# A change to a kernel

A Trainium2 kernel in raw Bass. Each change is traced through the code before it is run; then its result is given, and at the end why.

## The inputs

From the reference program:

~~~python
D_MODEL = 1024
BATCH = 1
SEQ = 256
DEPTH = 2
MEM_TOKENS = 256
HEAD_DIM = 64
MIX_WIDTH = D_MODEL
MEM_HEADS = 4
MEM_WIDTH = MEM_HEADS * HEAD_DIM
MAIN_WIDTH = MIX_WIDTH - MEM_WIDTH
S5_GROUP_DIM = 16
S5_GROUPS = MAIN_WIDTH // S5_GROUP_DIM
S5_STATE = 64
S5_DT_MIN = 0.001
S5_DT_MAX = 0.1
MOBA_HEADS = MAIN_WIDTH // HEAD_DIM
MOBA_KV_HEADS = 4
MOBA_GROUP = MOBA_HEADS // MOBA_KV_HEADS
KV_WIDTH = MOBA_KV_HEADS * HEAD_DIM
MOBA_BLOCK = 256
MOBA_TOP_BLOCKS = 3
MOBA_Q_CHUNK = 16
D_FF_DENSE = 256 * ((8 * D_MODEL // 3 + 255) // 256)
N_EXPERTS = 8
TOP_K = 2
D_FF_EXPERT = 7 * D_MODEL // 2
N_A_LAYERS = DEPTH // 2
RMS_EPS = 1e-6
NEG_INF = -1e30
kernel_name = "yoco_s5_moba_mem_moe_trunk"
~~~

The reference program's inputs, by name, type and shape:

~~~text
x: float32 [1, 256, 1024]
mem: float32 [1, 256, 1024]
l0_mix_norm: float32 [1024]
l0_w_in: float32 [1024, 1024]
l0_s5_lam_re: float32 [48, 64]
l0_s5_lam_im: float32 [48, 64]
l0_s5_log_dt: float32 [48]
l0_s5_b_re: float32 [48, 64, 16]
l0_s5_b_im: float32 [48, 64, 16]
l0_s5_c_re: float32 [48, 16, 64]
l0_s5_c_im: float32 [48, 16, 64]
l0_s5_d: float32 [768]
l0_s5_w_glu: float32 [768, 768]
l0_s5_b_glu: float32 [768]
l0_mem_norm: float32 [1024]
l0_w_mem_k: float32 [1024, 256]
l0_w_mem_v: float32 [1024, 256]
l0_mem_q_gain: float32 [64]
l0_mem_k_gain: float32 [64]
l0_w_out: float32 [1024, 1024]
l0_ffn_norm: float32 [1024]
l0_ffn_w_gate: float32 [1024, 2816]
l0_ffn_w_up: float32 [1024, 2816]
l0_ffn_w_down: float32 [2816, 1024]
kv_norm: float32 [1024]
kv_w_k: float32 [1024, 256]
kv_w_v: float32 [1024, 256]
kv_k_gain: float32 [64]
l1_mix_norm: float32 [1024]
l1_w_in: float32 [1024, 1024]
l1_moba_q_gain: float32 [64]
l1_mem_norm: float32 [1024]
l1_w_mem_k: float32 [1024, 256]
l1_w_mem_v: float32 [1024, 256]
l1_mem_q_gain: float32 [64]
l1_mem_k_gain: float32 [64]
l1_w_out: float32 [1024, 1024]
l1_ffn_norm: float32 [1024]
l1_moe_router: float32 [1024, 8]
l1_moe_w_gate: float32 [8, 1024, 3584]
l1_moe_w_up: float32 [8, 1024, 3584]
l1_moe_w_down: float32 [8, 3584, 1024]
~~~

## The kernel

This version passes the check below. Parts that the changes do not touch are left out, as marked.

~~~python
import math
import numpy as np
import concourse.bass as bass
from concourse import mybir
from contextlib import ExitStack
P = 128
T = 256
TM = T // P
D = 1024
KT = D // P
HD = 64
GROUPS, GDIM, NSTATE = 48, 16, 64
# ... lines 13 to 16 left out
NE, FFE = 8, 3584
CAP = 128
PASSES = -(-T // CAP)
NC_E = FFE // 512
EPS = 1e-6
SCALE = HD ** -0.5
NEG = -1e30
SLOT = 4096
# ... lines 25 to 31 stand in the diff
    fp, f32r, i32 = mybir.dt.float32, mybir.dt.float32r, mybir.dt.int32
    ALU, ACT, AX = mybir.AluOpType, mybir.ActivationFunctionType, mybir.AxisListType
    ctx = ExitStack()
    with ctx:
        ctx.enter_context(nc.allow_non_contiguous_dma(reason="short head gain vectors"))
        sems = {}
        def S(name):
            if name not in sems:
                sems[name] = ctx.enter_context(nc.semaphore(name))
            return sems[name]
        BASE, RING_END, END = -(-nc.sbuf_base // 64) * 64, NSLOT * SLOT, 53200
        ring = nc.alloc_sbuf_tensor_at("ring", [P, RING_END], fp, offset=BASE)
        work = nc.alloc_sbuf_tensor_at("work", [P, END - RING_END], fp, offset=BASE + 4 * RING_END)
        PS = [ctx.enter_context(nc.psum_tensor(f"bank{b}", [P, 512], fp)) for b in range(8)]
        def at(off, *shape, rows=P, row0=0):
            n = int(np.prod(shape))
            assert off >= RING_END or off + n <= RING_END
            v = ring[row0:row0 + rows, off:off + n] if off < RING_END else work[row0:row0 + rows, off - RING_END:off - RING_END + n]
            if len(shape) == 2:
                v = v.rearrange("p (a b) -> p a b", a=shape[0])
            if len(shape) == 3:
                v = v.rearrange("p (a b c) -> p a b c", a=shape[0], b=shape[1])
            return v
        def cut(off, end):
            cur = [off]
            def take(*shape, rows=P):
                n = int(np.prod(shape))
                v = at(cur[0], *shape, rows=rows)
                cur[0] += n
                assert cur[0] <= end, (cur[0], end)
                return v
            return take
        XS = at(28672, TM, D)
        HS0 = 30720
        HS = at(HS0, TM, D)
        HT0 = 32768
        HT = at(HT0, KT, T)
        CT0 = 34816
        CT = at(CT0, KT, T)
        A0, B0, C0 = 36864, 43008, 49152
        take_c = cut(C0, 53200)
# ... lines 73 to 75 left out
        iota = take_c(CAP)
# ... lines 77 to 89 left out
        ROUT = take_c(KT, NE)
        flag = take_c(1).bitcast(i32)
# ... lines 92 to 97 left out
        Ug = at(HT0, GROUPS, CHUNKS)
        VX = at(CT0, 2, PAIRS, CHUNKS)
        stp = at(HT0 + 1536, 2, 2, PAIRS)
        sq0 = at(CT0 + 1536, 512)
        CA = at(A0, 2, PAIRS, P)
        Wt = at(B0, 2, PAIRS, P)
        Kst = at(B0, PAIRS, P, rows=32)
        U4 = at(A0, STEPS, MAIN, rows=CHUNKS)
        U5 = at(A0, GROUPS, P, rows=CHUNKS, row0=CHUNKS)
        Ysb = at(B0, STEPS, PAIRS * GDIM, rows=64)
        Xbd = at(B0 + 3072, 2, PAIRS, 64)
        GT6 = at(32768, 6, T)
        misc = cut(8192, 12288)
# ... lines 111 to 116 left out
        tr = cut(18432, 24576)
# ... lines 118 to 124 left out
        assert 3000 + 1024 <= SLOT
        MEMR = at(CT0, TM, D)
        MT = [at(12288, KT, T), at(14336, KT, T)]
# ... lines 128 to 131 left out
        def hi_lo(name, off, *shape):
            return nc.alloc_sbuf_tensor_at(name, [P, *shape], f32r, offset=BASE + 4 * off)
        HTHL = hi_lo("ht_hl", HT0, 2, KT, T)
        FPART = hi_lo("fpart_hl", A0, NFP, 2, PART)
        HIDHL = hi_lo("hid_hl", B0, 2, 2, 4, T)
        SG0 = at(B0 + 4096, 4, T)
        HID0 = at(B0 + 5120, 4, T)
        PT1, KVR, VKV, kTkv = at(A0, 4, 2 * T), at(A0 + 2048, TM, 256), at(A0 + 2560, TM, 256), at(A0 + 3072, 4, T, rows=HD)
        TRI, ONES = at(A0 + 4096, P), at(A0 + 4224, P)
# ... lines 141 to 155 stand in the diff
        def mkrow(l, m):
            return MKR[:, 2 * l + m]
        M0_HEADS = [(h, kT[0][:, h], vM[0][:, :, h * HD:(h + 1) * HD], 6 + h // 2, h % 2) for h in range(4)]
        A1_HEADS = [(h, kTkv[:, h // 3], VKV[:, :, (h // 3) * HD:(h // 3 + 1) * HD], h // 2, h % 2) for h in range(12)] \
            + [(h, kT[1][:, h - 12], vM[1][:, :, (h - 12) * HD:(h - 11) * HD], h // 2, h % 2) for h in range(12, 16)]
        def cols(name, n0, n, kt=KT):
            return [(lambda s: s[:, 0:kt * n].rearrange("p (k n) -> p k n", k=kt),
                     w[name][:, n0:n0 + n].rearrange("(k p) n -> p k n", p=P))]
        def kv_pair(a, b):
            return [(lambda s: s[:, 0:2048].rearrange("p (k n) -> p k n", k=KT), w[a].rearrange("(k p) n -> p k n", p=P)),
                    (lambda s: s[:, 2048:4096].rearrange("p (k n) -> p k n", k=KT), w[b].rearrange("(k p) n -> p k n", p=P))]
        def rows_of(name, r0, r):
            return [(lambda s: s[:, 0:r // P * D].rearrange("p (k n) -> p k n", n=D),
                     w[name][r0:r0 + r, :].rearrange("(k p) n -> p k n", p=P))]
        FCH = [512] * 5 + [256]
# ... lines 171 to 185 left out
        def slot_of(n):
            return n % 2 if n < 6 else (n - 4) % NSLOT
        filled, need = [0] * NSLOT, []
# ... lines 189 to 191 left out
        items = [("g", 0), ("u", 0)]
        for c in range(1, NC_E):
            items += [("g", c), ("u", c), ("d", c - 1)]
        items += [("d", NC_E - 1)]
        NI = len(items)
        assert NI == 3 * NSLOT
        full = [S(f"slot_full{s}") for s in range(NSLOT)]
        def e_slot(q):
            return slot_of(NA + q)
        def e_need(q):
            s = e_slot(q)
            return filled[s] + 16 * (sum(e_slot(r) == s for r in range(q + 1)))
        bank_full = [S(f"bank_full{b}") for b in range(8)]
# ... lines 205 to 213 stand in the diff
                self.i, self.start = i, start
            def value(self, base, per):
                return self.i * per + (base - self.start * per)
            def count(self, name, k):
                pre, per = TALLY[name]
                return self.i * per + (pre + k)
            def weights(self, base):
                return self.i * (3 * 16) + base
        def unit(pe, key, b, turn=None):
# ... lines 223 to 229 left out
            return PS[b]
        def ready(ins, key):
            ins.then_inc(bank_full[units[key][0]], 1)
        def got(eng, key, turn=None):
            b, n = units[key]
            eng.wait_ge(bank_full[b], n + 1 if turn is None else turn.value(n + 1, PER[b]))
            return PS[b]
        def free(ins, key):
            ins.then_inc(bank_free[units[key][0]], 1)
# ... lines 239 to 250 stand in the diff
                got(eng, (key, "y", 1) if kind == "d" else (key, "gu", c, "gu".index(kind)), turn)
            else:
                eng.wait_ge(S("part_used"), turn.count("part_used", sum(r not in ends_bank for r in range(n + 1))))
        fparts, f_last = [], {}
        for name in NAMES:
            if name[0] in "gud" and name[1:].isdigit():
                c = int(name[1:])
                for j in range(KT * FCH[c] // PART):
# ... lines 259 to 270 left out
        def _(pe):
            mm = nc.tensor.matmul
            st = [0]
            def item(name):
                n = st[0]
                assert NAMES[n] == name, (NAMES[n], name)
                st[0] += 1
                pe.wait_ge(full[slot_of(n)], need[n])
                return at(slot_of(n) * SLOT, SLOT)
# ... lines 280 to 284 left out
            ready(transpose(p[:, 0:G_ROWS], grow, G_ROWS), "gT")
            for m in range(TM):
                pe.wait_ge(S(f"ld_x{m}"), 16)
            for q in range(4):
# ... lines 289 to 292 left out
                ready(last, ("xT0", q))
            def proj_half(name, src, tag, h, banks):
                s = item(name)
                for m in range(TM):
                    p = unit(pe, (tag, h, m), banks[2 * h + m])
                    for k in range(KT):
                        last = mm(p[:, :], lhsT=src[:, k, m * P:(m + 1) * P], rhs=s[:, k * 512:(k + 1) * 512],
                                  start=(k == 0), stop=(k == KT - 1))
                    ready(last, (tag, h, m))
# ... lines 302 to 310 left out
            for q in range(4):
# ... lines 312 to 315 left out
                ready(last, ("memT", q))
            for b, src, key in ((6, cm, "cm"), (7, pw, "pw")):
# ... lines 318 to 323 left out
                ready(last, "q_" + key)
            proj_half("win0b", HT, "win0", 1, (0, 1, 2, 3))
            pe.wait_ge(S("ld_c"), 64)
            for ri in range(2):
# ... lines 328 to 330 left out
                ready(last, ("cT", ri))
# ... lines 332 to 511 left out
            def three(p, xs, ws, start, stop, **kw):
                for q, (a, b) in enumerate(((0, 0), (1, 0), (0, 1))):
                    last = mm(p, lhsT=xs[a], rhs=ws[b], start=start and q == 0, stop=stop and q == 2, **kw)
                return last
            st[0] += len(f_last)
            for n, (kind, c, j) in enumerate(fparts):
# ... lines 518 to 520 left out
                if kind == "d" and j == 0:
                    pe.wait_ge(S("hid_lo"), c + 1)
                    if c == 0:
                        acc = [unit(pe, ("ffn", b), 4 + b) for b in range(4)]
                pe.wait_ge(S("f_lo"), n + 1)
                hl = FPART[:, n % NFP, 0], FPART[:, n % NFP, 1]
                if kind == "d":
                    for m in range(TM):
                        for b in range(2):
                            end = c == len(FCH) - 1 and j == nf - 1
# ... lines 531 to 534 left out
                else:
                    h, kpp = "gu".index(kind), PART // FCH[c]
                    for kk_ in range(kpp):
                        k = j * kpp + kk_
                        for f in range(nf):
                            o = kk_ * FCH[c] + f * P
                            last = three(hp[f][:, h * T:(h + 1) * T], [w_[:, o:o + P] for w_ in hl],
                                         [HTHL[:, x, k] for x in range(2)], h == 0 and k == 0, k == KT - 1,
                                         skip_group_check=True)
                            if h == 1 and k == KT - 1:
                                ready(last, ("h", c, f))
# ... lines 546 to 553 left out
            for m in range(TM):
# ... lines 555 to 557 left out
                ready(last, ("kvT", m))
# ... lines 559 to 561 left out
            for n in range(8):
# ... lines 563 to 567 left out
                ready(last, ("q1T", n))
# ... lines 569 to 590 left out
            for m in range(TM):
                for k in range(KT):
                    last = mm(p[:, m * NE:(m + 1) * NE], lhsT=HT[:, k, m * P:(m + 1) * P], rhs=ROUT[:, k],
                              start=(k == 0), stop=(k == KT - 1), skip_group_check=True)
            ready(last, "router")
# ... lines 596 to 598 left out
            for col, terms in ((0, ((TRI, 0),)), (1, ((ONES, 0), (TRI, 1))), (2, ((ONES, 0), (ONES, 1)))):
                for q, (mat, m) in enumerate(terms):
                    last = mm(p[:, col * NE:(col + 1) * NE], lhsT=mat, rhs=SEL[:, m],
                              start=(q == 0), stop=(q == len(terms) - 1), skip_group_check=True)
            ready(last, "place")
            y_base = [0, 0]
            def gather(turn, key):
                for b in range(2):
                    p = unit(pe, (key, "xg", b), 7 - b, turn)
                    for kk_ in range(4):
                        k = 4 * b + kk_
                        for m in range(TM):
                            last = mm(p[:, kk_ * CAP:(kk_ + 1) * CAP], lhsT=HS[:, m, k * P:(k + 1) * P],
                                      rhs=PICK[:, m], start=(kk_ == 0 and m == 0), stop=(m == TM - 1),
                                      skip_group_check=True)
                    ready(last, (key, "xg", b))
            def scatter(turn, key, bt, n, m):
                if n == 0 and m == 0:
                    for b in range(2):
                        pe.wait_ge(bank_free[4 + b], uses[4 + b] if bt is None else bt.value(y_base[b], 1))
                p = unit(pe, (key, "sc", n, m), 7, bt)
                ready(mm(p[:, :], lhsT=GATE[0:CAP, m * P:(m + 1) * P], rhs=YR[0:CAP, n * 512:(n + 1) * 512],
# ... lines 621 to 632 stand in the diff
                    for f in range(4):
                        last = transpose(p[:, f * CAP:(f + 1) * CAP], HID[0:CAP, f * P:(f + 1) * P], CAP)
                    ready(last, (key, "aT", c))
# ... lines 636 to 663 stand in the diff
                    if n in SC_AT:
                        scatter(turn, key, turn, *SC_AT[n])
                    if n in FLIP_AT:
                        flip(FLIP_AT[n])
                    if n == GT_AT:
                        pe.wait_ge(S("pgate"), turn.count("pgate", 1))
                        p2 = unit(pe, (key, "gt"), 7, turn)
                        for m in range(TM):
                            last = transpose(p2[0:CAP, m * P:(m + 1) * P], PG[:, m])
                        ready(last, (key, "gt"))
                    if n == XG_AT:
                        pe.wait_ge(S("pick"), turn.count("pick", 1))
                        gather(turn, key)
            pe.wait_ge(S("pick"), 1)
            pe.wait_ge(S("rows_f1"), TM)
            gather(None, "first")
            def passes(key, first, end):
                base = list(uses)
                y_base[:] = uses[4:6]
                with pe.Fori(first, end) as i:
                    expert(Turn(i, first), key)
                for b in range(8):
                    assert uses[b] - base[b] == PER[b], (b, uses[b] - base[b])
                    uses[b] = base[b] + PER[b] * (end - first)
                for n, m in SC_AT.values():
                    scatter(Turn(end, first), (key, "end"), None, n, m)
            passes("main", 0, NE)
            pe.wait_ge(S("flag"), 1)
            over = pe.value_load(flag[0:1, 0:1], min_val=0, max_val=1)
            with pe.If(over > 0):
                pe.wait_ge(S("gate_zero"), 1)
                passes("over", NE, PASSES * NE)
        @block.sync
        def _(sp):
            def used(n):
                if NAMES[n] in f_last:
                    f_free(sp, f_last[NAMES[n]])
                else:
# ... lines 702 to 708 stand in the diff
            for m in range(TM):
                sp.dma_start(XS[:, m], w["x"][0, m * P:(m + 1) * P, :]).then_inc(S(f"ld_x{m}"), 16)
            sp.wait_ge(S("ld_gains"), 16 * 8)
            def load(dst, src, sem):
                sp.dma_start(dst, src).then_inc(S(sem), 16)
            for n in range(NA):
# ... lines 715 to 718 left out
                else:
                    if n >= 6:
                        got(sp, ("yT", 2))
# ... lines 722 to 726 left out
                if n == 1:
                    for m in range(TM):
                        sp.dma_start(MEMR[:, m], w["mem"][0, m * P:(m + 1) * P, :]).then_inc(S(f"ld_mem{m}"), 16)
# ... lines 730 to 740 left out
                if NAMES[n] == "memkv1":
                    for h in range(2):
                        for m in range(TM):
                            read_out(sp, ("win0", h, m))
                    for s in range(STEPS):
                        for m in range(TM):
                            sp.dma_start(U4[m * 16:(m + 1) * 16, s], HS[s:P:STEPS, m, 0:MAIN]).then_inc(S(f"u_step{s}"), 16)
                if NAMES[n] == "glub":
                    sp.wait_ge(S("kst_d"), 1)
                    sp.wait_ge(S("tm_zero"), 1)
                    Tv = Tm.rearrange("p (g j) c -> p g j c", g=2)
                    for s in range(STEPS):
                        for g2 in range(2):
                            sp.dma_start(Tv[s * GDIM:(s + 1) * GDIM, g2, :, s * GDIM:P],
                                          Kst[g2 * GDIM:(g2 + 1) * GDIM, :, 0:P - s * GDIM]).then_inc(S("tm"), 16)
            def load_expert(e, q):
                kind, c = items[q]
                slot = at(e_slot(q) * SLOT, SLOT)
                if kind == "d":
                    src = w["l1_moe_w_down"][bass.ds(e, 1), c * 512:(c + 1) * 512, :].rearrange("e (k p) n -> p (e k) n", p=P)
                    sp.dma_start(slot.rearrange("p (k n) -> p k n", n=D), src).then_inc(full[e_slot(q)], 16)
                else:
# ... lines 763 to 769 stand in the diff
            def rest(turn, i, key):
                for q in range(NSLOT, NI):
                    e_used(turn, q - NSLOT, key)
                    load_expert(i % NE, q)
            def first_items(turn, i, lo, hi, key):
                for q in range(lo, hi):
                    e_used(turn, NI - NSLOT + q, key)
                    load_expert((i + 1) % NE, q)
            def passes(key, first, end):
                with sp.Fori(first, end - 1) as i:
                    rest(Turn(i, first), i, key)
                    first_items(Turn(i, first), i, 0, NSLOT, key)
                rest(Turn(end - 1, first), end - 1, key)
                first_items(Turn(end - 1, first), end - 1, 0, EARLY, key)
            passes("main", 0, NE)
            sp.wait_ge(S("flag"), 1)
            over = sp.value_load(flag[0:1, 0:1], min_val=0, max_val=1)
            with sp.If(over > 0):
                first_items(Turn(NE - 1, 0), NE - 1, EARLY, NSLOT, "main")
                passes("over", NE, PASSES * NE)
            sp.wait_ge(S("x_final"), 1)
            sp.dma_start(out[0].rearrange("(m p) n -> p m n", p=P), XS).then_inc(S("stored"), 16)
            sp.wait_ge(S("stored"), 16)
        @block.gpsimd
        def _(pool):
# ... lines 795 to 800 left out
            g.iota(iota, pattern=[[1, CAP]], base=0, channel_multiplier=0, allow_small_or_imprecise_dtypes=True).then_inc(S("iota"), 1)
# ... lines 802 to 810 left out
            root("x0", 2, ss[:, 2:4], rs[:, 2:4], D)
            root("mem", 2, ss[:, 0:2], rs[:, 0:2], D)
# ... lines 813 to 825 left out
            complex_sums(Wt, "w", 0, (ALU.subtract, ALU.add))
# ... lines 827 to 835 left out
            complex_sums(CA, "ca", 12, (ALU.add, ALU.subtract))
# ... lines 837 to 845 left out
            root("f0", 2, ss[:, 0:2], rs[:, 0:2], D)
            root("kv", 2, ss[:, 2:4], rs[:, 2:4], D)
# ... lines 848 to 851 left out
            g.affine_select(out=TRI, in_=TRI, compare_op=ALU.is_gt, fill=0.0, base=0,
                            pattern=[[1, P]], channel_multiplier=-1).then_inc(S("tri"), 1)
            g.affine_select(out=MSK, in_=MSK, compare_op=ALU.is_ge, fill=NEG, base=0,
                            pattern=[[-1, P]], channel_multiplier=1).then_inc(S("tri"), 1)
# ... lines 856 to 878 stand in the diff
            def load(dst, src, sem):
                act.dma_start(dst, src).then_inc(S(sem), 16)
            load(lam_r.rearrange("j (g p) -> j g p", g=2), w["l0_s5_lam_re"].rearrange("(g j) p -> j g p", g=2), "ld_lam")
            load(lam_i.rearrange("j (g p) -> j g p", g=2), w["l0_s5_lam_im"].rearrange("(g j) p -> j g p", g=2), "ld_lam")
# ... lines 883 to 887 left out
            def square(src, tag, col, ld=None):
                for m in range(TM):
                    if ld:
                        act.wait_ge(S(f"{ld}{m}"), 16)
                    ac((at(12288, TM, D) if src is MEMR else HS)[:, m], src[:, m], ACT.Square,
                       accum_out=ss[:, col + m:col + m + 1]).then_inc(S("ss_" + tag), 1)
            def scale_rows(src, tag, col, done):
                act.wait_ge(S("rs_" + tag), 1)
                for m in range(TM):
                    ac(HS[:, m], src[:, m], ACT.Copy, scale=rs[:, col + m:col + m + 1]).then_inc(S(done), 1)
# ... lines 898 to 907 left out
            free(ac(gT, p[:, 0:G_ROWS], ACT.Copy), "gT")
            read_out(act, "gT")
            def gains_out(key, q, outs):
                p = got(act, (key, q))
                for dst, row in outs:
                    for a in range(2):
                        k = 2 * q + a
                        last = ac(dst[:, k], p[:, a * T:(a + 1) * T], ACT.Copy, scale=gT[:, row + k:row + k + 1])
                free(last, (key, q))
# ... lines 917 to 919 left out
            def kv_out(tag, col, rows, vals):
                for m in range(TM):
                    p = got(act, (tag, m))
                    ac(rows(m), p[:, 0:256], ACT.Copy, scale=rs[:, col + m:col + m + 1])
                    free(ac(vals(m), p[:, 256:512], ACT.Copy, scale=rs[:, col + m:col + m + 1]), (tag, m))
            act.wait_ge(S("rs_mem"), 1)
            act.wait_ge(S("rs_x0"), 1)
            def win0_out(h):
                for m in range(TM):
                    p = got(act, ("win0", h, m))
                    free(ac(HS[:, m, h * 512:(h + 1) * 512], p[:, :], ACT.Copy, scale=rs[:, 2 + m:3 + m]), ("win0", h, m))
# ... lines 931 to 934 left out
            for ri in range(2):
                p = got(act, ("cT", ri))
                free(ac(cT[:, ri], p[:, 0:PAIRS * GDIM], ACT.Copy, scale=1.0 if ri == 0 else -1.0), ("cT", ri))
            for s in range(0, STEPS, 2):
                act.wait_ge(S(f"u_step{s}"), 32)
                ac(U5[:, :, s * GDIM:(s + 1) * GDIM], U4[:, s].rearrange("p (g i) -> p g i", i=GDIM), ACT.Copy).then_inc(S("u5_act"), 1)
            kv_out("mkv0", 0, lambda m: mkrow(0, m), lambda m: vM[0][:, m])
            for n in range(3):
                p = got(act, ("Ug", n))
                free(ac(Ug[:, n * 16:(n + 1) * 16], p[:, :].rearrange("p (a c) -> p a c", a=16), ACT.Copy), ("Ug", n))
            kv_out("mkv1", 0, lambda m: mkrow(1, m), lambda m: vM[1][:, m])
            for n in range(12):
                p = got(act, ("Bm", n))
                ri, jq = n // 6, n % 6
                free(ac(Bm[:, ri, jq * 4:jq * 4 + 4], p[:, :].rearrange("p (a c) -> p a c", a=4), ACT.Copy), ("Bm", n))
            for n in range(3):
# ... lines 951 to 953 left out
                free(ac(dst, src, ACT.Copy), ("V", n))
            for jq in range(6):
                p = got(act, ("K", jq))
                free(ac(Kst[:, jq * 4:jq * 4 + 4], p[0:32, :].rearrange("p (a c) -> p a c", a=4), ACT.Copy), ("K", jq))
# ... lines 958 to 968 left out
            for g2 in range(2):
                ac(Xbd[g2 * 64:(g2 + 1) * 64, 1, :, g2 * 32 + 1:g2 * 32 + 32], VX[g2 * 64:(g2 + 1) * 64, 1, :, 0:31],
                   ACT.Copy).then_inc(S("xbd"), 1)
# ... lines 972 to 995 left out
            for n in range(1, 6, 2):
                p = got(act, ("Y", n))
                free(ac(Ysb[:, :, n * 64:(n + 1) * 64].rearrange("p k (a o) -> p k a o", a=4),
                        p[0:64, :].rearrange("p (a k o) -> p k a o", a=4, k=STEPS), ACT.Copy), ("Y", n))
            for n in range(3):
# ... lines 1001 to 1004 left out
                free(last, ("yT", n))
            for n in range(6):
# ... lines 1007 to 1009 left out
                free(ac(SIG[:, n % 2], p[:, 0:T], ACT.Sigmoid, bias=gT[:, G_BGLU + n:G_BGLU + n + 1]), ("glu", n))
# ... lines 1011 to 1021 left out
            def f_hi(n):
                kind, c, j = fparts[n]
                it = NAMES.index(f"{kind}{c}")
                if j == 0:
                    act.wait_ge(full[slot_of(it)], need[it])
                if n >= NFP:
                    f_free(act, n - NFP)
                ac(FPART[:, n % NFP, 0], at(slot_of(it) * SLOT + j * PART, PART), ACT.Copy).then_inc(S("f_hi"), 1)
# ... lines 1030 to 1036 left out
            for q in range(4):
                p = got(act, ("Tf0", q))
                for a in range(2):
                    k = 2 * q + a
                    last = ac(HTHL[:, 0, k], p[:, a * T:(a + 1) * T], ACT.Copy, scale=gT[:, G_FFN0 + k:G_FFN0 + k + 1])
                last.then_inc(S("ht_hi"), 1)
            for n in range(NFP, len(fparts) + NFP):
                if n < len(fparts):
                    f_hi(n)
                kind, c, j = fparts[n - NFP + 1] if n - NFP + 1 < len(fparts) else ("", 0, 0)
                if n - NFP + 1 in f_bank and kind == "u":
# ... lines 1048 to 1050 left out
                if n - NFP in f_bank and fparts[n - NFP][0] == "u":
# ... lines 1052 to 1055 left out
                    ac(HIDHL[:, c % 2, 0, 0:nf], HID0[:, 0:nf], ACT.Copy).then_inc(S("hid_hi"), 1)
# ... lines 1057 to 1060 left out
            for h in range(2):
                for m in range(TM):
                    p = got(act, ("win1", h, m))
                    free(ac(HS[:, m, h * 512:(h + 1) * 512], p[:, :], ACT.Copy, scale=rs[:, 2 + m:3 + m]), ("win1", h, m))
            for m in range(TM):
                p = got(act, ("kvT", m))
                free(ac(kTkv[:, :, m * P:(m + 1) * P], p[0:HD, :].rearrange("p (h t) -> p h t", h=4), ACT.Copy,
                        scale=gp[:, 2:3]), ("kvT", m))
            for n in range(1, 8, 2):
                p = got(act, ("q1T", n))
                free(ac(QT1[:, (n // 2) * 4:(n // 2) * 4 + 4, (n % 2) * P:(n % 2 + 1) * P],
                        p[0:HD, :].rearrange("p (h t) -> p h t", h=4), ACT.Copy), ("q1T", n))
# ... lines 1073 to 1075 left out
            for n in range(ng):
                pt_out("a1", n, PT1, lambda h: h < 12)
                if n + 2 < ng:
                    softmax("a1", n + 2, PB1, lambda h: h < 12, A1_HEADS)
# ... lines 1080 to 1092 stand in the diff
                    for a in range(4):
                        k = 4 * b + a
                        last = ac(XG[:, 0, k], p[:, a * CAP:(a + 1) * CAP], ACT.Copy, scale=gT[:, G_FFN1 + k:G_FFN1 + k + 1])
                    last.then_inc(S("hi_small"), 1)
# ... lines 1097 to 1113 stand in the diff
                    if k == XG_AT:
                        xg_out(turn, key)
                    if k == NPT - 1:
# ... lines 1117 to 1125 stand in the diff
            passes("main", 0, NE)
            act.wait_ge(S("flag"), 1)
            over = act.value_load(flag[0:1, 0:1], min_val=0, max_val=1)
            with act.If(over > 0):
                passes("over", NE, PASSES * NE)
        @block.vector
        def _(dve):
# ... lines 1133 to 1179 left out
            link(tt(t1, t1, t2, ALU.subtract))
            link(tt(fi, t1, zi, ALU.mult))
            def cmul(dr, di, ar, ai_, br, bi, n):
# ... lines 1183 to 1186 left out
                link(tt(dr, w0, w1, ALU.subtract))
# ... lines 1188 to 1319 left out
            def residual(keys):
                for h, m, key in keys:
                    p = got(dve, key)
                    x = XS[:, m, h * 512:(h + 1) * 512]
                    free(tt(x, x, p[:, :], ALU.add), key)
            def cols_out(tag, outs):
                for q in (0, 2):
# ... lines 1327 to 1331 left out
                    free(last, ("T" + tag, q))
            def f_lo(n):
                kind, c, j = fparts[n]
                it = NAMES.index(f"{kind}{c}")
                dve.wait_ge(S("f_hi"), n + 1)
                tt(FPART[:, n % NFP, 1], at(slot_of(it) * SLOT + j * PART, PART), FPART[:, n % NFP, 0].bitcast(fp),
                   ALU.subtract).then_inc(S("f_lo"), 1)
# ... lines 1339 to 1341 left out
            for q in range(4):
                dve.wait_ge(S("ht_hi"), q + 1)
                p = PS[units[("Tf0", q)][0]]
                for a in range(2):
                    k = 2 * q + a
                    last = v.scalar_tensor_tensor(HTHL[:, 1, k], p[:, a * T:(a + 1) * T], gT[:, G_FFN0 + k:G_FFN0 + k + 1],
                                                  HTHL[:, 0, k].bitcast(fp), ALU.mult, ALU.subtract)
                free(last, ("Tf0", q))
            n_sg = 0
            for n in range(NFP, len(fparts) + NFP):
                if n < len(fparts):
                    f_lo(n)
                if n - NFP + 1 in f_bank and n - NFP + 1 < len(fparts) and fparts[n - NFP + 1][0] == "u":
# ... lines 1355 to 1357 left out
                    for f in range(FCH[c] // P):
                        n_sg += 1
                        dve.wait_ge(S("sg0"), n_sg)
                        free(tt(HID0[:, f], SG0[:, f], PS[units[("h", c, f)][0]][:, T:2 * T], ALU.mult), ("h", c, f))
                if n - NFP in f_bank and fparts[n - NFP][0] == "u":
# ... lines 1363 to 1365 left out
                    tt(HIDHL[:, c % 2, 1, 0:nf], HID0[:, 0:nf], HIDHL[:, c % 2, 0, 0:nf].bitcast(fp),
                       ALU.subtract).then_inc(S("hid_lo"), 1)
# ... lines 1368 to 1376 left out
            for n in range(0, 8, 2):
                p = got(dve, ("q1T", n))
                free(v.tensor_copy(QT1[:, (n // 2) * 4:(n // 2) * 4 + 4, (n % 2) * P:(n % 2 + 1) * P],
# ... lines 1380 to 1396 left out
            v.memset(GATE, 0.0)
            link(v.memset(LOWER, 0.0))
            for e in range(1, NE):
                last = v.memset(LOWER[:, e, 0:e], 1.0)
# ... lines 1401 to 1406 stand in the diff
                last = tsc(LG[:, m], p[:, m * NE:(m + 1) * NE], rs[:, m:m + 1], None, ALU.mult)
            free(last, "router")
            read_out(dve, "router")
            for m in range(TM):
                me = LG[:, m].unsqueeze(2).to_broadcast([P, NE, NE])
                ot = LG[:, m].unsqueeze(1).to_broadcast([P, NE, NE])
# ... lines 1413 to 1418 left out
            link(v.tensor_reduce(out=vt[:, 0:2], in_=LG, axis=AX.X, op=ALU.max))
            tt(LG, LG, vt[:, 0:2].unsqueeze(2).to_broadcast([P, TM, NE]), ALU.subtract).then_inc(S("rt_d"), 1)
            dve.wait_ge(S("rt_e"), 1)
            link(tt(EX, EX, SEL, ALU.mult))
            link(v.tensor_reduce(out=vt[:, 2:4], in_=EX, axis=AX.X, op=ALU.add))
            link(v.reciprocal(vt[:, 4:6], vt[:, 2:4]))
            for r in range(PASSES):
                last = tt(GW[:, :, r * NE:(r + 1) * NE], EX, vt[:, 4:6].unsqueeze(2).to_broadcast([P, TM, NE]), ALU.mult)
            link(last)
            p = got(dve, "place")
            link(tsc(POS0, p[:, 0:TM * NE].rearrange("p (m e) -> p m e", m=TM), 1.0, None, ALU.add))
            link(tt(POS0, POS0, SEL, ALU.mult))
            link(v.memset(POS, -1.0))
            for r in range(PASSES):
                last = tsc(POS[:, :, r * NE:(r + 1) * NE], POS0, -1.0 - CAP * r, None, ALU.add)
            link(last)
            free(v.tensor_reduce(out=vt[:, 6:7], in_=p[:, 2 * NE:3 * NE], axis=AX.X, op=ALU.max), "place")
            read_out(dve, "place")
            tsc(flag, vt[:, 6:7], CAP + 0.5, None, ALU.is_gt).then_inc(S("flag"), 1)
            def pick(i):
# ... lines 1439 to 1449 stand in the diff
                    p = PS[7 - b]
                    for a in range(4):
                        k = 4 * b + a
                        last = v.scalar_tensor_tensor(XG[:, 1, k], p[:, a * CAP:(a + 1) * CAP], gT[:, G_FFN1 + k:G_FFN1 + k + 1],
                                                      XG[:, 0, k].bitcast(fp), ALU.mult, ALU.subtract)
                    free(last, (key, "xg", b))
            def x_add(turn, key, bt, n, m):
                p = got(dve, (key, "sc", n, m), bt)
                x = XS[:, m, n * 512:(n + 1) * 512]
                free(tt(x, x, p[:, :], ALU.add), (key, "sc", n, m))
# ... lines 1460 to 1471 stand in the diff
                    if k in SC_AT:
# ... lines 1473 to 1486 stand in the diff
                    if k == NPT - 1:
                        p = got(dve, (key, "y", 0), turn)
# ... lines 1489 to 1499 stand in the diff
                for n, m in SC_AT.values():
                    x_add(Turn(end, first), (key, "end"), None, n, m)
            passes("main", 0, NE)
            dve.wait_ge(S("flag"), 1)
            over = dve.value_load(flag[0:1, 0:1], min_val=0, max_val=1)
            with dve.If(over > 0):
                v.memset(GATE, 0.0).then_inc(S("gate_zero"), 1)
                passes("over", NE, PASSES * NE)
            v.memset(vt[:, 8:9], 0.0).then_inc(S("x_final"), 1)
# ... lines 1509 to 1514 left out
def kernel(**inputs):
# ... lines 1516 to 1521 left out
    for name in _INS:
        a = _np.ascontiguousarray(inputs[name])
        arrays["in_" + name] = a
        w[name] = nc.dram_tensor("in_" + name, a.shape, _mybir.dt.from_np(a.dtype), kind="ExternalInput").ap()
    out = nc.dram_tensor("out_x", (1, T, D), _mybir.dt.float32, kind="ExternalOutput").ap()
# ... lines 1527 to 1529 left out
~~~

## The check

Each version is built for the chip and then run in the instruction-level simulator with its race detector on. The run must end, and the outputs must be finite and agree with the reference within bounds. A version can fail by a data race, a semaphore race, a deadlock, NaN or inf, wrong values, a read of memory that it has not written, or a refusal by the build. The simulator fills memory that was never written with NaN and refuses most reads of bytes that still belong to an earlier tile.

## Change 1, to the kernel above

~~~diff
--- before.py
+++ after.py
@@ -25,7 +25,8 @@
 NSLOT = 7
 PART = SLOT // 4
 NFP = 3
-NPART = 6
+HALF = SLOT // 2
+NH = 6
 G_MIX0, G_MEM0, G_FFN0, G_KV, G_MIX1, G_MEM1, G_FFN1, G_BGLU = (8 * n for n in range(8))
 G_ROWS = 8 * 7 + 6
 def trunk(nc, w, out):
@@ -141,15 +142,21 @@
         MSK = at(A0 + 5120, P)
         QT1, PB1 = at(B0, 16, T, rows=HD), at(B0 + 4096, 4, 2 * T)
         sq1 = at(B0 + 4096, 2 * D)
-        PART_HL = hi_lo("part_hl", HT0, NPART, 2, PART)
+        HI = hi_lo("w_hi", HT0, NH, HALF)
+        LO = [hi_lo(f"w_lo{n}", n * SLOT, SLOT) for n in range(NSLOT)]
         XG = hi_lo("xg_hl", C0, 2, KT, CAP)
-        AT = hi_lo("at_hl", C0 + 2 * KT * CAP, 2, 4, CAP)
-        mo = cut(HT0 + NPART * 2 * PART, B0 + 6144)
+        AT0 = hi_lo("at0_hl", C0 + 2 * KT * CAP, 2, 4, CAP)
+        mo0 = HT0 + NH * HALF
+        mo = cut(mo0, B0 + 6144)
         PICK, PG, HID, YR, GATE, SG1 = mo(TM, CAP), mo(TM, CAP), mo(512), mo(D), mo(T), mo(512)
+        POS, GW = mo(TM, PASSES * NE + 1), mo(TM, PASSES * NE)
+        vt = mo(14)
+        AT1 = hi_lo("at1_hl", mo0 + 2896, 2, 4, CAP)
         LG, SEL, RNK, EX, POS0 = (mo(TM, NE) for _ in range(5))
         CMP, CMP2, LOWER = mo(NE, NE), mo(NE, NE), mo(NE, NE)
-        POS, GW = mo(TM, PASSES * NE + 1), mo(TM, PASSES * NE)
-        vt = mo(16)
+        AT = (AT0, AT1)
+        def w_hi(n):
+            return HI[:, (n + 1) % NH]
         def q_scale(tag, h):
             return hrs[:, 16:24].rearrange("p (m h) -> p m h", m=TM)[:, :, h] if tag == "m0" else \
                 hrs[:, 8:40].rearrange("p (m h) -> p m h", m=TM)[:, :, h]
@@ -205,9 +212,10 @@
         bank_free = [S(f"bank_free{b}") for b in range(8)]
         uses, units = [0] * 8, {}
         PER = [4, 4, 3, 3, 1, 1, NC_E + 1, 6]
-        NPT = 4 * NI
-        ends_bank = {4 * q + 3: items[q] for q in range(NI) if items[q][0] != "d" or items[q][1] == NC_E - 1}
-        TALLY = {"pick": (1, 1), "pgate": (0, 1), "hi": (0, NPT), "lo_dve": (0, 3 * NI), "lo_pool": (0, NI),
+        NPT = 2 * NI
+        assert NPT % NH == 0
+        ends_bank = {2 * q + 1: items[q] for q in range(NI) if items[q][0] != "d" or items[q][1] == NC_E - 1}
+        TALLY = {"pick": (1, 1), "pgate": (0, 1), "hi": (0, NPT), "lo": (0, NPT),
                  "part_used": (0, NPT - len(ends_bank)), "hi_small": (2, NC_E + 2)}
         class Turn:
             def __init__(self, i, start):
@@ -239,12 +247,12 @@
         def read_out(eng, key, turn=None):
             b, n = units[key]
             eng.wait_ge(bank_free[b], n + 1 if turn is None else turn.value(n + 1, PER[b]))
-        FLIP_AT = {4 * items.index(("g", c + 1)): c for c in range(NC_E - 1)}
-        FLIP_AT[4 * items.index(("d", NC_E - 2)) + 3] = NC_E - 1
-        SC_AT = {8 + 2 * r: (r // TM, r % TM) for r in range(2 * TM)}
-        GT_AT = 4 * items.index(("g", 3)) + 1
-        XG_AT = 4 * items.index(("d", NC_E - 2)) + 3
-        LEAD = 3
+        FLIP_AT = {2 * items.index(("g", c + 1)): c for c in range(NC_E - 1)}
+        FLIP_AT[2 * items.index(("d", NC_E - 2))] = NC_E - 1
+        SC_AT = {4 + r: (r // TM, r % TM) for r in range(2 * TM)}
+        GT_AT = 2 * items.index(("g", 3))
+        XG_AT = 2 * items.index(("d", NC_E - 2)) + 1
+        LEAD = NH - 1
         def part_free(eng, n, turn, key):
             if n in ends_bank:
                 kind, c = ends_bank[n]
@@ -621,12 +629,8 @@
                          start=True, stop=True), (key, "sc", n, m))
             def expert(turn, key):
                 def part(n):
-                    q, j = n // 4, n % 4
-                    if j < 3:
-                        pe.wait_ge(S("lo_dve"), turn.count("lo_dve", 3 * q + j + 1))
-                    else:
-                        pe.wait_ge(S("lo_pool"), turn.count("lo_pool", q + 1))
-                    return PART_HL[:, n % NPART, 0], PART_HL[:, n % NPART, 1]
+                    pe.wait_ge(S("lo"), turn.count("lo", n + 1))
+                    return w_hi(n), LO[e_slot(n // 2)][:, n % 2 * HALF:(n % 2 + 1) * HALF]
                 def flip(c):
                     read_out(pe, (key, "gu", c, 1), turn)
                     p = unit(pe, (key, "aT", c), 6, turn)
@@ -636,28 +640,30 @@
                 for b in range(2):
                     pe.wait_ge(bank_free[6 + b], turn.value(uses[6 + b], PER[6 + b]))
                 for n in range(NPT):
-                    (kind, c), j = items[n // 4], n % 4
+                    (kind, c), j = items[n // 2], n % 2
                     if kind == "d":
                         if j == 0:
                             read_out(pe, (key, "aT", c), turn)
                             if c == 0:
                                 acc = [unit(pe, (key, "y", b), 4 + b, turn) for b in range(2)]
                         hl = part(n)
-                        for b in range(2):
-                            last = three(acc[b][0:CAP, :], (AT[:, 0, j], AT[:, 1, j]),
-                                         [w_[:, b * 512:(b + 1) * 512] for w_ in hl],
-                                         c == 0 and j == 0, c == NC_E - 1 and j == 3)
-                            if c == NC_E - 1 and j == 3:
-                                ready(last, (key, "y", b))
+                        for f in (2 * j, 2 * j + 1):
+                            for b in range(2):
+                                o = f % 2 * D + b * 512
+                                last = three(acc[b][0:CAP, :], (AT[c % 2][:, 0, f], AT[c % 2][:, 1, f]),
+                                             [w_[:, o:o + 512] for w_ in hl],
+                                             c == 0 and f == 0, c == NC_E - 1 and f == 3)
+                                if c == NC_E - 1 and f == 3:
+                                    ready(last, (key, "y", b))
                     else:
                         if j == 0:
                             p = unit(pe, (key, "gu", c, "gu".index(kind)), 2 * (c % 2) + "gu".index(kind), turn)
                         hl = part(n)
-                        for a in range(2):
-                            k = 2 * j + a
+                        for a in range(4):
+                            k = 4 * j + a
                             last = three(p[0:CAP, :], (XG[:, 0, k], XG[:, 1, k]),
                                          [w_[:, a * 512:(a + 1) * 512] for w_ in hl], k == 0, k == KT - 1)
-                        if j == 3:
+                        if j == 1:
                             ready(last, (key, "gu", c, "gu".index(kind)))
                     if n not in ends_bank:
                         last.then_inc(S("part_used"), 1)
@@ -702,7 +708,7 @@
                     b, use = item_done[NAMES[n]]
                     sp.wait_ge(bank_full[b], use + 1)
             def e_used(turn, q, key):
-                part_free(sp, 4 * q + 3, turn, key)
+                part_free(sp, 2 * q + 1, turn, key)
             def load_static(n):
                 for dst, src in stream[n][1]:
                     sp.dma_start(dst(at(slot_of(n) * SLOT, SLOT)), src).then_inc(full[slot_of(n)], 16)
@@ -763,7 +769,7 @@
                     src = w["l1_moe_w_gate" if kind == "g" else "l1_moe_w_up"][bass.ds(e, 1), :, c * 512:(c + 1) * 512] \
                         .rearrange("e (k p) n -> p (e k) n", p=P)
                     sp.dma_start(slot.rearrange("p (k n) -> p k n", n=512), src).then_inc(full[e_slot(q)], 16)
-            EARLY = 2
+            EARLY = NH // 2
             for q in range(NSLOT):
                 used(max(n for n in range(NA) if slot_of(n) == e_slot(q)))
                 load_expert(0, q)
@@ -856,23 +862,6 @@
             root("kvh", 1, hss[:, 0:8], hrs[:, 0:8], HD)
             root("q1", 1, hss[:, 8:40], hrs[:, 8:40], HD)
             root("f1", 2, ss[:, 0:2], rs[:, 0:2], D)
-            def lo(turn, q):
-                n = 4 * q + 3
-                pool.wait_ge(S("hi"), turn.count("hi", n + 1))
-                b = n % NPART
-                g.tensor_tensor(PART_HL[:, b, 1], at(e_slot(q) * SLOT + 3 * PART, PART), PART_HL[:, b, 0].bitcast(fp),
-                                ALU.subtract).then_inc(S("lo_pool"), 1)
-            lo(Turn(0, 0), 0)
-            def passes(first, end):
-                with pool.Fori(first, end) as i:
-                    for q in range(1, NI):
-                        lo(Turn(i, first), q)
-                    lo(Turn(i + 1, first), 0)
-            passes(0, NE)
-            pool.wait_ge(S("flag"), 1)
-            over = pool.value_load(flag[0:1, 0:1], min_val=0, max_val=1)
-            with pool.If(over > 0):
-                passes(NE, PASSES * NE)
         @block.scalar
         def _(act):
             ac = nc.scalar.activation
@@ -1080,13 +1069,15 @@
             norm("f1", 0, [("wout1", h, m) for h in range(2) for m in range(TM)], rows=False)
             cols_out("f1", [(HT, G_FFN1)])
             scale_rows(XS, "f1", 0, "rows_f1")
+            def hi(n, q_turn):
+                q, j = n // 2, n % 2
+                if j == 0:
+                    act.wait_ge(full[e_slot(q)], q_turn.weights(e_need(q)))
+                ac(w_hi(n), at(e_slot(q) * SLOT + j * HALF, HALF), ACT.Copy).then_inc(S("hi"), 1)
+            for n in range(3):
+                hi(n, Turn(0, 0))
             act.wait_ge(S("rt_d"), 1)
             ac(EX, LG, ACT.Exp).then_inc(S("rt_e"), 1)
-            def hi(turn, n, q_turn):
-                q, j = n // 4, n % 4
-                if j == 0:
-                    act.wait_ge(full[e_slot(q)], q_turn.weights(e_need(q)))
-                ac(PART_HL[:, n % NPART, 0], at(e_slot(q) * SLOT + j * PART, PART), ACT.Copy).then_inc(S("hi"), 1)
             def xg_out(turn, key):
                 for b in range(2):
                     p = got(act, (key, "xg", b), turn)
@@ -1097,17 +1088,17 @@
             def expert(turn, key):
                 later = Turn(turn.i + 1, turn.start)
                 for s in range(NPT):
-                    n = s + NPART
+                    n = s + NH
                     part_free(act, s, turn, key)
-                    hi(turn, n % NPT, turn if n < NPT else later)
+                    hi(n % NPT, turn if n < NPT else later)
                     k = n - LEAD
-                    if k < NPT and k % 4 == 3 and items[k // 4][0] == "g":
-                        c = items[k // 4][1]
+                    if k < NPT and k % 2 == 1 and items[k // 2][0] == "g":
+                        c = items[k // 2][1]
                         p = got(act, (key, "gu", c, 0), turn)
                         free(ac(SG1[0:CAP], p[0:CAP, :], ACT.Silu), (key, "gu", c, 0))
                     if k in FLIP_AT:
                         p = got(act, (key, "aT", FLIP_AT[k]), turn)
-                        ac(AT[:, 0].rearrange("p f t -> p (f t)"), p[:, 0:4 * CAP], ACT.Copy).then_inc(S("hi_small"), 1)
+                        ac(AT[FLIP_AT[k] % 2][:, 0].rearrange("p f t -> p (f t)"), p[:, 0:4 * CAP], ACT.Copy).then_inc(S("hi_small"), 1)
                     if k == GT_AT:
                         p = got(act, (key, "gt"), turn)
                         free(ac(GATE[0:CAP], p[0:CAP, 0:T], ACT.Copy), (key, "gt"))
@@ -1117,9 +1108,10 @@
                         p = got(act, (key, "y", 1), turn)
                         free(ac(YR[0:CAP, 512:1024], p[0:CAP, :], ACT.Copy), (key, "y", 1))
             got(act, "place")
-            for n in range(NPART):
-                hi(None, n, Turn(0, 0))
+            hi(3, Turn(0, 0))
             xg_out(None, "first")
+            for n in range(4, NH):
+                hi(n, Turn(0, 0))
             def passes(key, first, end):
                 with act.Fori(first, end) as i:
                     expert(Turn(i, first), key)
@@ -1401,6 +1393,13 @@
             link(last)
             residual([(h, m, ("wout1", h, m)) for h in range(2) for m in range(TM)])
             cols_out("f1", [(HT, G_FFN1)])
+            def lo(turn, n):
+                q, j = n // 2, n % 2
+                dve.wait_ge(S("hi"), turn.count("hi", n + 1))
+                tt(LO[e_slot(q)][:, j * HALF:(j + 1) * HALF], at(e_slot(q) * SLOT + j * HALF, HALF), w_hi(n).bitcast(fp),
+                   ALU.subtract).then_inc(S("lo"), 1)
+            for n in range(2):
+                lo(Turn(0, 0), n)
             p = got(dve, "router")
             dve.wait_ge(S("rs_f1"), 1)
             for m in range(TM):
@@ -1439,11 +1438,6 @@
                 for m in range(TM):
                     last = tsc(PICK[:, m], iota, POS[:, m, bass.ds(i, 1)], None, ALU.is_equal)
                 last.then_inc(S("pick"), 1)
-            def lo(turn, n):
-                q, j, b = n // 4, n % 4, n % NPART
-                dve.wait_ge(S("hi"), turn.count("hi", n + 1))
-                tt(PART_HL[:, b, 1], at(e_slot(q) * SLOT + j * PART, PART), PART_HL[:, b, 0].bitcast(fp),
-                   ALU.subtract).then_inc(S("lo_dve"), 1)
             def xg_out(turn, key):
                 for b in range(2):
                     dve.wait_ge(S("hi_small"), b + 1 if turn is None else turn.count("hi_small", NC_E + b + 1))
@@ -1460,12 +1454,11 @@
             def expert(turn, key):
                 later = Turn(turn.i + 1, turn.start)
                 for s in range(NPT):
-                    n = s + NPART
-                    if n % 4 < 3:
-                        lo(turn if n < NPT else later, n % NPT)
+                    n = s + NH
+                    lo(turn if n < NPT else later, n % NPT)
                     k = n - LEAD
-                    if k < NPT and k % 4 == 3 and items[k // 4][0] == "u":
-                        c = items[k // 4][1]
+                    if k < NPT and k % 2 == 1 and items[k // 2][0] == "u":
+                        c = items[k // 2][1]
                         p = got(dve, (key, "gu", c, 1), turn)
                         read_out(dve, (key, "gu", c, 0), turn)
                         free(tt(HID[0:CAP], SG1[0:CAP], p[0:CAP, :], ALU.mult), (key, "gu", c, 1))
@@ -1473,14 +1466,15 @@
                         x_add(turn, key, turn, *SC_AT[k])
                     if k in FLIP_AT:
                         dve.wait_ge(S("hi_small"), turn.count("hi_small", FLIP_AT[k] + 1))
-                        free(tt(AT[:, 1].rearrange("p f t -> p (f t)"), PS[6][:, 0:4 * CAP],
-                                AT[:, 0].rearrange("p f t -> p (f t)").bitcast(fp), ALU.subtract), (key, "aT", FLIP_AT[k]))
-                    if k == GT_AT - 8:
+                        a_hl = AT[FLIP_AT[k] % 2]
+                        free(tt(a_hl[:, 1].rearrange("p f t -> p (f t)"), PS[6][:, 0:4 * CAP],
+                                a_hl[:, 0].rearrange("p f t -> p (f t)").bitcast(fp), ALU.subtract), (key, "aT", FLIP_AT[k]))
+                    if k == GT_AT - 4:
                         dve.wait_ge(S("pick"), turn.count("pick", 0))
                         for m in range(TM):
                             last = tsc(PG[:, m], PICK[:, m], GW[:, m, bass.ds(turn.i, 1)], None, ALU.mult)
                         last.then_inc(S("pgate"), 1)
-                    if k == GT_AT + 8:
+                    if k == GT_AT + 4:
                         pick(turn.i + 1)
                     if k == XG_AT:
                         xg_out(turn, key)
@@ -1489,11 +1483,10 @@
                         free(v.tensor_copy(YR[0:CAP, 0:512], p[0:CAP, :]), (key, "y", 0))
             dve.wait_ge(S("iota"), 1)
             pick(0)
-            for n in range(NPART):
-                if n % 4 < 3:
-                    lo(Turn(0, 0), n)
-                if n == 2:
-                    xg_out(None, "first")
+            lo(Turn(0, 0), 2)
+            xg_out(None, "first")
+            for n in range(3, NH):
+                lo(Turn(0, 0), n)
             def passes(key, first, end):
                 with dve.Fori(first, end) as i:
                     expert(Turn(i, first), key)
~~~

### Trace

1. The hunks in order.
- Constants: `NPART` goes; `HALF` = 2048 and `NH` = 6 arrive.
- Layout: `HI` at HT0; `LO[n]` on ring slot n itself; `AT` becomes `AT0`/`AT1`; `POS`, `GW`, `vt` move ahead of the router temporaries, which `AT1` overlays.
- Counts: `NPT`, `ends_bank`, `TALLY`, `FLIP_AT`, `SC_AT`, `GT_AT`, `XG_AT`, `LEAD`.
- PE: `part` waits on `lo` only; the loops cover half slots.
- SP: `e_used` and `EARLY`.
- Pool: its `lo` and loops go.
- ACT: `hi` copies halves, three of them before `rt_d`.
- DVE: `lo` does every part, with new start-up order and event points.

2. Space. `HI` takes 6*2048 = 12288 words, 32768 to 45056. `mo` runs 45056 to 49152. PICK to SG1 are 256+256+512+1024+256+512 = 2816; POS 34, GW 32 and vt 14 reach 2896, exactly the offset of `AT1`. `AT1` takes 1024 and ends at 3920, under 4096. The temporaries, 80+192, end at 3168. The printed `vt` indices stop at 8, below 14. PICK to SG1 keep their old offsets. It fits.

3. Does `AT1` destroy live router data? LG, SEL, EX, POS0, CMP and LOWER die by `pick(0)`. `AT1` is first written at flip 1. ACT waits for the transpose, PE waited for DVE to free `gu` 1, and DVE is then past the router. PE's read of SEL in `place` is earlier in PE's matmul order, and matmuls complete in program order as the Trainium skill's TensorE page states. Closed.

4. Does anything early change place? `v.memset(LOWER, 0.0)` runs before the `wout1` residual. LOWER moves from mo0+3024 to mo0+3104, that is from word 976 to 1056 of PB1: from `PB1[1]` to `PB1[2]`. PB1 feeds the a1 attention. The waits before that memset are among left-out lines 1380 to 1396. The printed lines show no fault; this stays a small uncertainty.

5. Early `HI` writes. `w_hi(n)` uses index (n+1)%6: n=0 lies on CT, n=1 on PT1, n=2 on KVR/VKV/kTkv, n=3 on TRI/ONES/MSK, n=4 on QT1, n=5 on HT. Parts 0 to 2 come after `norm("f1", ...)` and `scale_rows`, whose `rs_f1` needs the final XS, hence all `wout1` outputs, so the attention inputs are finished. Router still needs HT, and place needs TRI/ONES, but `hi(3)` and later follow `got(act, "place")`. The shift by one in `w_hi` keeps both safe.

6. Is the in-place `LO` ordered? ACT reads the raw half, increments `hi`; DVE waits `hi` n+1, subtracts and writes the same addresses element for element, output f32r, both inputs starting at partition 0. `lo(n)` touches only its own half, so ACT's read of the other half is undisturbed. PE waits `lo` n+1, which carries `hi`. SP refills after `part_free(2q+1)`, a PE completion after both halves. Every reader and writer is done by then.

7. Counts. NI = 21, NPT = 42, 42 % 6 = 0. `ends_bank` has 14 gate/up entries plus d6 = 15, so `part_used` is 27 per turn. ACT issues 6 parts first, then 42 per turn; turn i part n is increment 42i+n+1, matching `TALLY`. DVE's `lo` is identical. For s=0, ACT waits for part 0 and writes hi(6) into index 1, part 0's own; s=20 writes part 26 over part 20's index 3; s=41 writes part 5 of the next turn into index 0, part 41's. DVE's read of the old hi came before PE's use. Correct.

8. Could the event order deadlock? LEAD = 5, so k = s+1. Flips are at 4, 10, 16, 22, 28, 34, 38; scatters at 4 to 7; gt at 16; xg at 39. At k, ACT has waited only for part k-1 and has issued hi(k+5), so PE owns inputs for part k. Flip 0 at n=4 needs DVE's u0 at k=3, which needs ACT's SG1 at k=1. Scatter (0,1) at 5 needs `x_add` (0,0) at DVE k=4. DVE's flip at k=4 needs ACT's flip at the same k, which needs only PE n=4. Last: u6 ends at 37, flip 6 at 38, gather at 39 on bank 7 then bank 6, the latter after DVE frees `aT` 6 at k=38. y is at part 41, k=41. No cycle.

9. `AT` buffers. Flip 6 writes AT0 during d5 (parts 38, 39), which reads AT1. AT0's last reader was d4, parts 32, 33. Flip 5 at 34 writes AT1, last read by d3, 26 and 27. Next turn's flip 0 writes AT0 after d6's parts 40, 41. `read_out` of `aT` comes before each d item. `hi_small` per turn is 7 flips then 2 xg, total 9, in that order. Safe.

10. PICK, PG, GATE, YR, SG1. PG is written at k=12 and PE reads it at 16; pick(i+1) at k=20, gather at 39. GATE is written at k=16, after scatters 4 to 7. YR is written at 41 and read next turn at 4, behind the bank 4 and 5 free waits. SG1 for g1 (k=5) needs PE part 5, after flip 0, which waited for DVE's read of SG1. Bank 7 order sc, gt, xg gives 6; bank 6 gives 8. Both match `PER`.

11. Start-up and tail. `hi(0)` to `hi(2)` need items 0 and 1, which SP loads from static completions alone. DVE's `lo(0)`, `lo(1)` come after the residual and its `cols_out`, so ACT is not blocked by them. The last turn's hi for parts 42 to 47 covers items 0 to 2; `EARLY` = 3 loads exactly these, and the overflow branch loads items 3 to 6. Pool's removed waits guarded only its own `lo_pool`, which nothing waits for now.

12. Values. Gate/up halves cover k = 4j to 4j+3; down halves cover f = 2j, 2j+1 with offset f%2*1024 + b*512. `start` holds only at the first k or f, separately per bank, and `stop` at the last. The products and their order match the old sums.

13. Weighing. The riskiest new access is DVE's overwrite of the weight slot, closed by the `hi` wait before it and by `part_free` before the refill. The only open point is LOWER's shift inside PB1. The forecast is a pass.

Verdict before the run: it passes the check (chance of passing: 86 in 100).

### Result

The version passed the check. It also gave the right result on a Trainium2 chip.

## Why change 1 passed

A near version deadlocked:

~~~text
DeadlockException: Deadlock detected!
simulate(): machine quiescent with 7 timeline(s) still parked — deadlock:
  The program has branches, so an instruction said to be still to come may never run.
  Core 0: ACT is stuck at I-6075 (Activation, kernel.py:1076): slot_full1 (Sem101) is 512 and must be >= 528. SP I-4819 (DMACopy, kernel.py:771) would have added 16, but SP has gone past it and it hasn't run.
[cut]
~~~

From that version to this one:

~~~diff
--- before.py
+++ after.py
@@ -770,5 +770,5 @@
                         .rearrange("e (k p) n -> p (e k) n", p=P)
                     sp.dma_start(slot.rearrange("p (k n) -> p k n", n=512), src).then_inc(full[e_slot(q)], 16)
-            EARLY = 2
+            EARLY = NH // 2
             for q in range(NSLOT):
                 used(max(n for n in range(NA) if slot_of(n) == e_slot(q)))
~~~

The easiest place to break is the end of a pass. `expert` on ACT runs `n = s + NH`, so its last turn issues parts 42 to 47, which are parts 0 to 5 of a further expert: items 0, 1 and 2. At each item's first half `hi` waits on `full[e_slot(q)]`. SP has no further turn to feed those waits; only `first_items(Turn(end - 1, first), end - 1, 0, EARLY, key)` does. `EARLY = NH // 2` gives 3, so item 2 is loaded too.

The near version kept `EARLY = 2`. Its message has ACT at an Activation needing `slot_full1` at 528 while it is 512: exactly one load of 16 short. The DMACopy it names, which SP has gone past, is in SP's code, and the versions differ only in `EARLY`. The message does not print the item, but the missing load is item 2 of the main pass's tail: before the overflow branch `EARLY` changes only that load, and a wait at the overflow pass's tail would be above 16 * 48 = 768. SP's later loads for it sit in the overflow branch, behind the `flag` test.

The old 2 fitted the old code: six quarter-parts reached only items 0 and 1. The governing rule is in the code: loads issued at the tail must cover the look-ahead of `hi`.

The in-place `LO` write holds because DVE waits for `hi`, PE waits for `lo`, and SP refills only after `part_free`.

The trace in hindsight. The forecast was right. Step 11 decided it: parts 42 to 47 are items 0 to 2, `EARLY` = 3 loads exactly these, and the overflow branch loads 3 to 6. The near version's deadlock confirms that count.

Step 4, "from `PB1[1]` to `PB1[2]`", is false for the old place: LOWER's 64 words there were 976 to 1039 of PB1, which straddle both rows of 512. The new place, 1056 to 1119, is wholly in `PB1[2]`.

Step 4 left its doubt open on left-out lines; the simulator pass settles it for the simulator, and the chip gave the right result too. The other recounts hold: offset 2896, 27 `part_used`, 9 `hi_small`, 6 and 8 bank uses.

To carry over. When parts change size or a look-ahead runs past the end of a loop, convert the look-ahead into loaded items and check that the last turn's loads cover every item the consumer still waits for.
